# A change to a kernel

A Trainium2 kernel in Tile. Each change is traced through the code before it is run; then its result is given, and at the end why.

## The inputs

From the reference program:

~~~python
D_MODEL = 1024
BATCH = 1
SEQ = 256
DEPTH = 1
HEAD_DIM = 64
N_HEADS_FOX = 8
N_HEADS_DIL = 8
D_FOX = N_HEADS_FOX * HEAD_DIM
D_DIL = N_HEADS_DIL * HEAD_DIM
D_MIX = D_FOX + D_DIL
D_PROJ = 3 * D_FOX + 3 * D_DIL + N_HEADS_FOX
DIL_PATTERNS = ((128, 1), (512, 4), (2048, 16))
BLOCK = 128
ROPE_THETA = 10000.0
N_GROUPS = 4
EXPERTS_PER_GROUP = 8
N_EXPERTS = N_GROUPS * EXPERTS_PER_GROUP
TOP_K_INNER = 2
D_EXPERT = 512
EPS = 1e-6
NEG = -1e30
FORGET_BIAS_INIT = 3.0
CHUNK = 64
MIX_WIDTH = D_MODEL
LRU_WIDTH = MIX_WIDTH // 2
LRU_BLOCKS = 8
LRU_BLOCK = LRU_WIDTH // LRU_BLOCKS
CONV_WIDTH = 4
LRU_C = 8.0
ATT_WIDTH = MIX_WIDTH - LRU_WIDTH
ATT_HEADS = 8
ATT_HEAD_DIM = ATT_WIDTH // ATT_HEADS
LEFT_CHUNKS = 8
BAND_CHUNKS = LEFT_CHUNKS + 1
REL_CLIP = 128
MEM_LEN = 256
MEM_HEADS = 4
MEM_HEAD_DIM = D_MODEL // MEM_HEADS
PEER_HEADS = 8
N_KEYS = 128
N_EXPERTS_2 = N_KEYS * N_KEYS
PEER_TOPK = 16
PEER_KEY_DIM = 128
PEER_QUERY_DIM = 2 * PEER_KEY_DIM
PEER_BLOCK = 128
def setup_inputs(seed=0):
    out = dict(first_inputs(seed))
    for name, value in second_inputs(seed + 1).items():
        if name != "x":
            out[name + "_2"] = value
    return out
def setup_inputs(seed=0):
    import zlib
    import numpy as np
    out = dict(_drawn_inputs(seed))
    spreads = {}
    factors = {'q_norm_fox': 3.856,
     'k_norm_fox': 2.754,
     'k_norm_dil': 3.004,
     'b_router_group': 8.0,
     'b_router_expert': 4.252,
     'norm_mix_2': 2.795,
     'conv_b_2': 3.351,
     'gate_a_b_2': 8.0,
     'gate_x_b_2': 8.0,
     'norm_grp_a_2': 4.079,
     'norm_grp_b_2': 4.422,
     'norm_cross_2': 8.0,
     'norm_mem_2': 8.0,
     'norm_ffn_2': 23.165,
     'norm_final_2': 7.89}
    for name, (base, spread) in spreads.items():
        noise = np.random.default_rng([zlib.crc32(name.encode()), seed]).standard_normal(out[name].shape)
        drawn = base * np.exp(spread * noise) if base else spread * noise
        out[name] = __import__('jax').numpy.asarray(drawn.astype(out[name].dtype))
    for name, factor in factors.items():
        out[name] = (out[name] * factor).astype(out[name].dtype)
    return out
~~~

## The kernel

This version passes the check below. Parts that the changes do not touch are left out, as marked.

~~~python
from contextlib import ExitStack
import concourse.bass as bass
import concourse.tile as tile
from concourse import mybir
F32 = mybir.dt.float32
F32R = mybir.dt.float32r
BF = mybir.dt.bfloat16
F16 = mybir.dt.float16
I32 = mybir.dt.int32
U32 = mybir.dt.uint32
AF = mybir.ActivationFunctionType
OP = mybir.AluOpType
AX = mybir.AxisListType
PSUM = bass.MemoryType.PSUM
EPS = 1e-6
NEG = -1e30
CAP = 32
NSLOT = 3
NSLOT2 = 2
WL = 4
EXTRA = 4
EXTRA2 = 4
SPAN = (slice(0, 128), slice(128, 384))
def body(tc, A, out):
    nc = tc.nc
    pin = tc.keep_in_program_order
    V, S, G, T = nc.vector, nc.scalar, nc.gpsimd, nc.tensor
    es = ExitStack()
    pool = lambda **k: es.enter_context(tc.tile_pool(**k))
    keep = pool(name="keep", bufs=1)
    sm = pool(name="sm", bufs=3)
    weights = ExitStack()
    stream = weights.enter_context(tc.tile_pool(name="stream", bufs=NSLOT, side="right"))
    split = weights.enter_context(tc.tile_pool(name="split", bufs=4, side="right"))
    until = ExitStack()
    stream2 = until.enter_context(tc.tile_pool(name="stream2", bufs=NSLOT2, side="right"))
    psa = pool(name="psa", bufs=4, space=PSUM)
    banks = ExitStack()
    psb = banks.enter_context(tc.tile_pool(name="psb", bufs=4, space=PSUM))
    def bank(p="b", name=None):
        q = psa if p == "a" else psb
        return q.tile([128, 512], F32, name="ps" + p, tag="ps" + p)
    ring = [stream] * NSLOT + [stream2] * NSLOT2
    def new_slot(p=None):
        if p is None:
            p = ring.pop(0)
            if not hasattr(p, "tile"):
                return p
            ring.append(p)
        return p.tile([128, 2048], F32, name="slot", tag="slot")
    def keep_clock(n):
        ps = bank("b")
        for _ in range(n):
            pin(T.matmul(ps[:, 0:128], lhsT=onesq, rhs=onesq, start=True, stop=True))
    def half_slot(src, i, pieces=1):
        t = new_slot()
        n = 2048 // pieces
        for j in range(pieces):
            nc.sync.dma_start(out=t[:, j * n:(j + 1) * n], in_=src[i][:, j * n:(j + 1) * n])
        return t
    def slots(src):
        if isinstance(src, list):
            yield from src
            return
        for i in range(2):
            yield half_slot(src, i)
    x = keep.tile([128, 2, 1024], F32, name="x")
    col = keep.tile([128, A["col"].shape[1]], F32, name="col")
# ... lines 69 to 76 left out
    COL = {}
    at = 128
# ... lines 79 to 85 left out
    def new_parts():
        return [keep.tile([128, 8, 256], F32R, name=n, tag=n) for n in ("xh", "xl")]
    xh, xl = new_parts()
    onesq = keep.tile([128, 128], F32, name="onesq")
    G.memset(onesq, 1.0)
    R = keep.tile([128, 256], F32, name="R")
    sp8 = keep.tile([128, 4], F32, name="sp8")
    sm8 = keep.tile([128, 4], F32, name="sm8")
    def rsqrt(ms, scale, n):
        u = sm.tile([128, n], F32, tag="rs_u", name="rs_u")
        V.tensor_scalar(u, ms, scale, EPS, op0=OP.mult, op1=OP.add)
        y = sm.tile([128, n], F32, tag="rs_y", name="rs_y")
        S.activation(y, u, AF.Ln)
        S.activation(y, y, AF.Exp, scale=-0.5)
        a = sm.tile([128, n], F32, tag="rs_a", name="rs_a")
        V.tensor_tensor(a, y, y, op=OP.mult)
        V.tensor_tensor(a, a, u, op=OP.mult)
        V.tensor_scalar(a, a, -0.5, 1.5, op0=OP.mult, op1=OP.add)
        r = sm.tile([128, n], F32, tag="rs_r", name="rs_r")
        V.tensor_tensor(r, a, y, op=OP.mult)
        return r
    class InOrder:
        def __init__(self):
            self.last = None
        def __call__(self, ins):
            if self.last is not None:
                tc.add_manual_dep(ins.ins, self.last.ins.name, mybir.DependencyInfo(
                    mybir.DependencyClass.NoSync, mybir.DependencyReason.DATA), reason="in order")
            self.last = ins
            return ins
    class Steady:
        def __init__(self):
            self.order = InOrder()
        def __getattr__(self, name):
            return lambda *a, **k: self.order(getattr(V, name)(*a, **k))
    beside, beside2 = [], []
    def tick():
        for lane in (beside2, beside):
            while lane:
                try:
                    next(lane[0])
                    break
                except StopIteration:
                    lane.pop(0)
    def drain():
        while beside or beside2:
            tick()
    room = []
    def scratch(shape, dt, name):
        if room:
            p, bufs = room[-1]
            return p.tile(shape, dt, tag=name, name=name, bufs=bufs)
        return split.tile(shape, dt, tag="wh", name=name)
    class Norm:
        def __init__(self, gain, src=None):
            self.src = x if src is None else src
            self.gain = gain
            self.ss = sm.tile([128, 2, 2], F32, tag="ss", name="ss")
        def half(self, h, wait=0, p="b"):
            for _ in range(wait):
                yield
# ... lines 147 to 164 left out
        def whole(self):
            for h in range(2):
                for _ in self.half(h):
                    pass
        def factor(self):
            s = sm.tile([128, 2], F32, tag="ss1", name="ss1")
            V.tensor_tensor(s, self.ss[:, :, 0], self.ss[:, :, 1], op=OP.add)
            return rsqrt(s, 1.0 / 1024, 2)
    def hi_lo(src, hi, lo, sub, V=V):
        if sub in "VG":
            V.tensor_copy(hi, src)
        else:
            S.activation(hi, src, AF.Copy)
        (V if sub in "vV" else G).tensor_tensor(lo, src, hi, op=OP.subtract)
    def matmul3(ps, a, b, start, stop):
        T.matmul(ps, lhsT=a[0], rhs=b[0], start=start, stop=False)
        T.matmul(ps, lhsT=a[0], rhs=b[1], start=False, stop=False)
        T.matmul(ps, lhsT=a[1], rhs=b[0], start=False, stop=stop)
    def parts(w, i, sub, V=V):
        wh = split.tile([128, 512], F32R, tag="wh", name="wh")
        wl = split.tile([128, 512], F32R, tag="wl", name="wl", bufs=WL)
        hi_lo(w.rearrange("p (k n) -> p k n", k=4)[:, i], wh, wl, sub, V)
        return wh, wl
    def stream3(x2, w, k0, ps, start, stop, subs="vgvv", made=()):
        for i in range(4):
            tick()
            wh, wl = made[i] if i < len(made) else parts(w, i, subs[(k0 + i) % len(subs)])
            for t in range(2):
                tt = slice(t * 128, (t + 1) * 128)
                matmul3(ps[t], (x2[0][:, k0 + i, tt], x2[1][:, k0 + i, tt]), (wh, wl), start and i == 0, stop and i == 3)
    def proj3(x2, src, p="a", subs="vgvv"):
        ps = [bank(p), bank(p)]
        for h, w in enumerate(slots(src)):
            stream3(x2, w, 4 * h, ps, h == 0, h == 1, subs)
        return ps
    def projT(x2, src, evac, p="a", subs="vgvv", flush=False, later=False, V=V):
        s = list(slots(src))
        ps = [bank(p).rearrange("p (j n) -> p j n", j=2) for b in range(2)]
# ... lines 203 to 212 left out
        def take():
            for b in range(2):
                evac(b, ps[b])
            yield
# ... lines 217 to 221 left out
    def spread(r, f=None, out=None):
        d = split.tile([128, 2, 128], F32, tag="wh", name="diag")
        for t in range(2):
            V.tensor_scalar(d[:, t], ident, r[:, t:t + 1], 1.0 if f is None else f, op0=OP.mult, op1=OP.mult)
        for _ in range(2):
            yield
        ps = bank("b")
        for t in range(2):
            pin(T.matmul(ps[:, t * 128:(t + 1) * 128], lhsT=onesq, rhs=d[:, t], start=True, stop=True))
        V.tensor_copy(R if out is None else out, ps[:, 0:256])
    def across(R, parts=slice(None)):
        return R[parts, None, :].to_broadcast([128 if parts == slice(None) else 64, 2, 256])
    def attend(ap, pairs, qk, mask, v, evac, ready):
        def scores(pr):
            P = ap.tile([128, 2, 384], F32, tag="P", name="P")
            mx = sm.tile([128, 2, 2], F32, tag="mx", name="mx")
            l = sm.tile([128, 2, 2], F32, tag="l", name="l")
# ... lines 239 to 256 left out
        def values(pr, P):
            PT = ap.tile([128, 2, 2, 256], F32, tag="PT", name="PT")
# ... lines 259 to 273 left out
        PP = []
# ... lines 275 to 283 left out
    def group_out(o2, sq, gaincols, c, ps, sumsq):
        g = gaincols[:, c:c + 1]
        S.activation(o2[0][:, c, :], ps, AF.Copy, scale=g)
        V.scalar_tensor_tensor(o2[1][:, c, :], ps, g, o2[0][:, c, :], op0=OP.mult, op1=OP.subtract)
        if c % 4 == 0:
            S.activation(sumsq, ps, AF.Square)
        else:
            S.activation(sq, ps, AF.Square)
            G.tensor_tensor(sumsq, sumsq, sq, op=OP.add)
    def put_heads(pt, g, t, qz, kT):
        pv = pt.rearrange("p (j n) -> p j n", j=4)
        tt = slice(t * 128, (t + 1) * 128)
        if g == 0:
            S.activation(qz[0:64, 0, :, tt], pv[0:64], AF.Copy)
            V.tensor_copy(qz[64:128, 1, :, tt], pv[64:128])
        else:
            S.activation(kT[:, :, tt], pv, AF.Copy)
    def mix_part(o2, w, g, sumsq, norm, subs="vgvv", made=()):
        box = []
        def factor():
            for _ in range(2):
                yield
            pr = bank("b")
            for t in range(2):
                pin(T.matmul(pr[:, t:t + 1], lhsT=sumsq[:, t * 128:(t + 1) * 128], rhs=ones_c, start=True, stop=True))
            box.append(rsqrt(pr[:, 0:2], 1.0 / 512, 2))
# ... lines 310 to 320 left out
    def mixer1(norm1, norm2, tab2, wr, fox, done):
        with tc.tile_pool(name="m1o", bufs=1) as po:
            o2 = [po.tile([128, 8, 256], F32R, name=f"o2{i}") for i in range(2)]
            sumsq = [po.tile([128, 256], F32, name=f"sumsq{g}") for g in range(2)]
            rest = []
            heads1(norm1, norm2, tab2, wr, o2, sumsq, rest, fox)
            done()
            with tc.tile_pool(name="nrm1", bufs=2) as p:
                room.append((p, 2))
                mix_part(o2, rest, 1, sumsq[1], norm2)
                drain()
                room.pop()
    def heads1(norm1, norm2, tab2, wr, o2, sumsq, rest, fox):
        with ExitStack() as e:
            p1 = e.enter_context(tc.tile_pool(name="m1", bufs=1))
            p2 = e.enter_context(tc.tile_pool(name="m1w", bufs=2))
            tab = p1.tile([128, A["tab1"].shape[1]], F32, name="tab")
# ... lines 338 to 344 left out
            wf = [p1.tile([128, 8, 8], F32R, name=f"wf{i}") for i in range(2)]
            r = p1.tile([128, 2], F32, name="r")
            r2 = p1.tile([128, 2], F32, name="r2")
            def factors():
                V.tensor_copy(r, norm1.factor())
                V.tensor_tensor(r2, r, r, op=OP.mult)
                V.tensor_scalar(r2, r2, 1.0 / 64, None, op0=OP.mult)
                yield
            g8 = p1.tile([128, 4, 64], F32, name="g8")
            V.tensor_scalar(g8[:, 0::2], gains[:, 0::2], 0.125, None, op0=OP.mult)
            V.tensor_copy(g8[:, 1::2], gains[:, 1::2])
            cg = p1.tile([128, 2, 2, 2, 64], F32, name="cg")
            def softplus():
                lam = COL["lam"]
                l1, l2, l3 = [p1.tile([128, 4], F32, name=f"l{i}") for i in range(3)]
# ... lines 360 to 377 left out
            def router():
                for _ in range(4):
                    yield
                hi_lo(tab2[:, 32:320].rearrange("p (k n) -> p k n", k=8), wr[0], wr[1], "v")
            def rope_gains():
                for g in range(2):
                    for t in range(2):
                        yield
                        for h in range(2):
                            gg = g8[:, 2 + g, 32 * h:32 * h + 32]
                            G.tensor_tensor(cg[:, g, t, 0, 32 * h:32 * h + 32], gg, cos2[:, t], op=OP.mult)
                            G.tensor_tensor(cg[:, g, t, 1, 32 * h:32 * h + 32], gg, sin2[:, t], op=OP.mult)
            cq = p1.tile([128, 2, 2, 8, 2], F32, name="cq")
            G.memset(cq, 1.0)
            lf = p1.tile([128, 2, 8], F32, name="lf")
            def forget():
# ... lines 394 to 402 left out
                fT = split.tile([8, 256], F32, tag="wh", name="fT")
# ... lines 404 to 408 left out
                fx = sm.tile([128, 2, 8], F32, name="fx")
                for t in range(2):
                    V.scalar_tensor_tensor(fx[:, t], pst[:, 8 * t:8 * t + 8], r[:, t:t + 1], COL["b_forget"], op0=OP.mult, op1=OP.add)
                fa = sm.tile([128, 2, 8], F32, name="fa")
# ... lines 413 to 427 left out
            vv = p1.tile([128, 2, 2, 512], F32, name="vv")
            qaT = [new_slot(fox)[:66].rearrange("p (h n) -> p h n", h=8) for _ in range(2)]
            qz = p1.tile([128, 2, 4, 256], F32, name="qz")
            G.memset(qz[64:128, 0], 0.0)
            G.memset(qz[0:64, 1], 0.0)
            kT = p1.tile([128, 4, 256], F32, name="kT")
            def head_norm(ps, t):
                n = p2.tile([128, 8, 64], F32, tag="w1", name="hn")
                pv = ps.rearrange("p (h d) -> p h d", h=8)
                S.activation(n, pv, AF.Square)
                ss = sm.tile([128, 8], F32, tag="hss", name="hss")
                V.tensor_reduce(ss, n, axis=AX.X, op=OP.add)
                f = rsqrt(ss, r2[:, t:t + 1], 8)
                V.tensor_scalar(f, f, r[:, t:t + 1], None, op0=OP.mult)
                V.tensor_tensor(n, pv, f[:, :, None].to_broadcast([128, 8, 64]), op=OP.mult)
                return n
            def fox_qk(ps, g):
                qa = []
                for t in range(2):
                    n = head_norm(ps[t], t)
                    qa.append(p2.tile([128, 8, 66], F32, tag="w2", name="qa"))
# ... lines 449 to 463 left out
            def dil_qk(ps, g):
                rc = []
                for t in range(2):
                    n = head_norm(ps[t], t)
                    c = p2.tile([128, 8, 64], F32, tag="w2", name="rc")
# ... lines 469 to 484 left out
            def heads(g):
                if g == 0:
                    qk = lambda h: (qaT[0][:, h], qaT[1][:, h])
                else:
                    qk = lambda h: (qz[:, h % 2, h // 2], kT[:, h // 2])
                sq = p2.tile([128, 256], F32, tag="osq", name="osq", bufs=1)
                yield from attend(p2, [(2 * i, 2 * i + 1) for i in range(4)], qk, lambda h: (foxm, dilm)[g],
                              lambda h, kb: vv[:, g, kb, h * 64:h * 64 + 64],
                              lambda pr, ps: group_out(o2, sq, COL["out_norm"], 4 * g + pr[0] // 2, ps, sumsq[g]), ready[g])
                if g == 0:
                    ring[0:0] = [fox] * 2
# ... lines 496 to 523 left out
    def moe(norm, tab, wr, extra, norm2, more, after):
        nonlocal xh, xl
        with ExitStack() as e:
            p1 = e.enter_context(tc.tile_pool(name="moe", bufs=1))
            p2 = e.enter_context(tc.tile_pool(name="moew", bufs=2))
            iota = tab[:, 0:32]
            low = p1.tile([128, 4], F32, name="low")
            V.tensor_scalar(low, iota[:, 0:4], -64.0, None, op0=OP.add)
            triS = p1.tile([128, 128], BF, name="triS")
            onesb = p1.tile([128, 128], BF, name="onesb")
# ... lines 534 to 539 left out
            zT = split.tile([36, 256], F32, tag="wh", name="zT")
# ... lines 541 to 545 left out
            z = p1.tile([128, 2, 36], F32, name="z")
            for t in range(2):
                V.scalar_tensor_tensor(z[:, t], pz[:, 36 * t:36 * t + 36], r[:, t:t + 1], COL["b_router"], op0=OP.mult, op1=OP.add)
            xs = p1.tile([128, 2, 1024], F32, name="xs")
# ... lines 550 to 553 left out
            small = [a[:, 64 * i:64 * i + 64].rearrange("p (t n) -> p t n", t=2)
                     for a in (tab[:, 32:288], more.tile([128, 256], F32, name="small", tag="wr0", bufs=1)) for i in range(4)]
            mg = p1.tile([128, 2], F32, name="mg")
            V.tensor_reduce(mg, zg, axis=AX.X, op=OP.max)
            gi = p1.tile([128, 2, 4], F32, name="gi")
            for t in range(2):
                V.scalar_tensor_tensor(gi[:, t], zg[:, t], mg[:, t:t + 1], low, op0=OP.is_ge, op1=OP.mult)
            gm = p1.tile([128, 2], F32, name="gm")
# ... lines 562 to 567 left out
            dg = p1.tile([128, 2, 4], F32, name="dg")
            V.tensor_tensor(dg, zg, mg[:, :, None].to_broadcast([128, 2, 4]), op=OP.subtract)
            eg = p1.tile([128, 2, 4], F32, name="eg")
            S.activation(eg, dg, AF.Exp)
            pg = p1.tile([128, 2], F32, name="pg")
            V.tensor_reduce(pg, eg, axis=AX.X, op=OP.add)
            V.reciprocal(pg, pg)
            top = p1.tile([128, 2, 8], F32, name="top")
            tix = p1.tile([128, 2, 8], U32, name="tix")
# ... lines 577 to 579 left out
            tif = p1.tile([128, 2, 2], F32, name="tif")
# ... lines 581 to 586 left out
            Sb = p1.tile([128, 2, 32], BF, name="Sb")
# ... lines 588 to 599 left out
            def dispatch(q):
                e4 = slice(4 * q, 4 * q + 4)
                D = p2.tile([128, 2, 4, 32], F32, tag="D", name="D", bufs=1)
                V.tensor_tensor(D, iota[:, None, None, :].to_broadcast([128, 2, 4, 32]),
                                pm[:, :, e4, None].to_broadcast([128, 2, 4, 32]), op=OP.is_equal)
                return D
            D = dispatch(0)
            gt = p1.tile([128, 2, 2], F32, name="gt")
            d1 = p1.tile([128, 2], F32, name="d1")
            V.tensor_tensor(d1, top[:, :, 1], top[:, :, 0], op=OP.subtract)
            S.activation(d1, d1, AF.Exp)
            d2 = p1.tile([128, 2], F32, name="d2")
# ... lines 612 to 619 left out
            novi = p1.tile([1, 1], I32, name="novi")
            def past():
                ov = small[7]
                V.tensor_scalar(ov, ppv, float(CAP), None, op0=OP.is_ge)
                V.tensor_tensor(ov, ov, St, op=OP.mult)
                V.tensor_tensor(gov, ov, gw, op=OP.mult)
                ovs = p1.tile([128, 1], F32, name="ovs")
                V.tensor_reduce(ovs, ov.rearrange("p t n -> p (t n)"), axis=AX.X, op=OP.add)
                pov = bank("b")
                T.matmul(pov[:1, 0:1], lhsT=ovs, rhs=ones_c, start=True, stop=True)
                V.tensor_copy(novi, pov[:1, 0:1])
            ring.extend(keep.tile([128, 2048], F32, name="slot", tag=n) for n in ("xh", "xl"))
            for q in range(8):
# ... lines 633 to 638 left out
                if q:
                    D = dispatch(q)
                Dg = p2.tile([128, 2, 4, 32], F32, tag="Dg", name="Dg", bufs=1)
                G.tensor_tensor(Dg, D, gw[:, :, 4 * q:4 * q + 4, None].to_broadcast([128, 2, 4, 32]), op=OP.mult)
                xgT = p2.tile([128, 8, 128], F32, tag="xgT", name="xgT", bufs=1)
# ... lines 644 to 651 left out
                DgT = p2.tile([128, 2, 128], F32, tag="DgT", name="DgT", bufs=1)
# ... lines 653 to 666 left out
                hs = p2.tile([128, 512], F32, tag="hs", name="hs")
                S.activation(hs, pgu[0], AF.Silu)
                V.tensor_tensor(hs, hs, pgu[1], op=OP.mult)
                hT = p2.tile([128, 4, 128], F32, tag="hT", name="hT", bufs=1)
# ... lines 671 to 674 left out
                for h in range(2):
# ... lines 676 to 683 left out
                    ye = p2.tile([128, 512], F32, tag="hs", name="ye")
# ... lines 685 to 696 left out
    def overflow(p2, novi, gov, xs, norm, norm2, more):
        nov = nc.values_load(novi[0:1, 0:1], min_val=0, max_val=512)
        with tc.If(nov > 0):
            again = Norm(norm.gain, xs)
            again.whole()
            for ex in range(32):
# ... lines 703 to 715 left out
                for t in range(2):
                    hs = p2.tile([128, 512], F32, tag="hs", name="hs")
                    S.activation(hs, pg[t], AF.Silu)
                    V.tensor_tensor(hs, hs, pu[t], op=OP.mult)
                    hT = p2.tile([128, 4, 128], F32, tag="hT", name="hT", bufs=1)
# ... lines 721 to 732 left out
    def memory_kv(p1, p2, kT, vm):
# ... lines 734 to 737 left out
        rm = p1.tile([128, 2], F32, name="rm")
        V.tensor_copy(rm, n.factor())
        for _ in spread(rm):
            pass
        def chunk(c):
            if c < 2:
                projT((xh, xl), A["w_kv"][c], lambda b, ps:
                      V.tensor_tensor(kT[:, 4 * c + 2 * b:4 * c + 2 * b + 2], ps, across(R), op=OP.mult))
                return
            ps = proj3((xh, xl), A["w_kv"][c])
            for t in range(2):
                S.activation(vm[:, t, (c - 2) * 512:(c - 1) * 512], ps[t], AF.Copy, scale=rm[:, t:t + 1])
        return chunk
    def mixer2(norm1, norm2, ahead):
        with ExitStack() as e:
            p1 = e.enter_context(tc.tile_pool(name="m2", bufs=1))
            p2 = e.enter_context(tc.tile_pool(name="m2w", bufs=2))
            act = InOrder()
            bias = p1.tile([128, 8, 384], F32, name="bias")
            gaw = p1.tile([128, 2, 4, 128], F32, name="gaw")
            nc.sync.dma_start(out=gaw, in_=A["gates"].rearrange("p (g c n) -> p g c n", g=2, c=4))
            r2 = p1.tile([128, 2], F32, name="r2")
            R8 = p1.tile([128, 256], F32, name="R8")
            def factors():
                yield
                r = norm1.factor()
                V.tensor_copy(r2, r)
                yield from spread(r)
            xp = p1.tile([128, 4, 259], F32, name="xp")
            gT = p1.tile([128, 4, 256], F32, name="gT")
            qz = p1.tile([128, 2, 4, 256], F32, name="qz")
            def zeros():
                pin(V.memset(xp[:, :, 0:3], 0.0))
                yield
                pin(G.memset(qz[64:128, 0], 0.0))
                pin(G.memset(qz[0:64, 1], 0.0))
            kT = p1.tile([128, 4, 256], F32, name="kT")
            vv = p1.tile([128, 2, 512], F32, name="vv")
            o2 = [p1.tile([128, 8, 256], F32R, name=f"o2{i}") for i in range(2)]
            sumsq = [p1.tile([128, 256], F32, name=f"sumsq{g}") for g in range(2)]
            def lru():
                xc = p1.tile([128, 4, 256], F32, name="xc")
                ri = p1.tile([128, 2, 4, 256], F32, name="ri")
                rg, ig = ri[:, 0], ri[:, 1]
                th = p1.tile([128, 4, 256], F32, name="th")
                cw = COL["conv_w"].rearrange("p (c j) -> p c j", c=4)
                def gate(c):
                    ps = bank("b")
                    for g in range(2):
                        pin(T.matmul(ps[:, g * 256:(g + 1) * 256], lhsT=gaw[:, g, c, :], rhs=xc[:, c, :], start=True, stop=True))
                    act(S.activation(rg[:, c], ps[:, 0:256], AF.Sigmoid, bias=COL["ga_b"][:, c:c + 1]))
                    act(S.activation(ig[:, c], ps[:, 256:512], AF.Sigmoid, bias=COL["gx_b"][:, c:c + 1]))
# ... lines 790 to 818 left out
                for c in range(4):
                    V.tensor_tensor_scan(xc[:, c], rg[:, c], th[:, c], 0.0, op0=OP.mult, op1=OP.add)
                    ya = p2.tile([128, 256], F32, tag="ya", name="ya")
# ... lines 822 to 825 left out
            sq = p1.tile([128, 256], F32, name="osq")
# ... lines 827 to 830 left out
            def take(c, b, ps):
                bb = slice(2 * b, 2 * b + 2)
                if c == 0:
                    V.tensor_tensor(xp[:, bb, 3:259], ps, across(R), op=OP.mult)
                elif c == 1:
                    V.tensor_tensor(gT[:, bb], ps, across(R), op=OP.mult)
                elif c == 2:
                    for u in range(2):
                        half = slice(64 * u, 64 * u + 64)
                        V.tensor_tensor(qz[half, u, bb], ps[half], across(R8, half), op=OP.mult)
                else:
                    V.tensor_tensor(kT[:, bb], ps, across(R), op=OP.mult)
            M2 = ("vgvv", "gvgv", "gGVGVGVG", "VGVvgvvg")
            def preload():
                yield
                pin(S.preload_act_table_set("natural_log_exp_and_others"))
# ... lines 847 to 869 left out
    def cross(norm1, kT, vm, norm2):
        with ExitStack() as e:
            p1 = e.enter_context(tc.tile_pool(name="cr", bufs=1))
            p2 = e.enter_context(tc.tile_pool(name="crw", bufs=2))
            qT = p1.tile([128, 8, 256], F32, name="qT")
            o2 = [p1.tile([128, 8, 256], F32R, name=f"o2{i}") for i in range(2)]
            def head(h):
# ... lines 877 to 882 left out
                mx = sm.tile([128, 2], F32, tag="cmx", name="cmx")
                V.tensor_reduce(mx, pv, axis=AX.X, op=OP.max, negate=True)
                P = p2.tile([128, 2, 256], F32, tag="cP", name="cP")
                l = sm.tile([128, 2], F32, tag="cl", name="cl")
# ... lines 887 to 897 left out
                PT = p2.tile([128, 2, 256], F32, tag="cPT", name="cPT")
# ... lines 899 to 907 left out
            def factors():
                yield
                yield from spread(norm1.factor(), 0.0625)
# ... lines 911 to 916 left out
            for h in range(2):
# ... lines 918 to 922 left out
                for c in range(2):
                    stream3(o2, w[c], 4 * h, pp[c], h == 0, h == 1, made=() if c else made)
                    if h == 1:
                        for t in range(2):
                            V.tensor_tensor(x[:, t, c * 512:(c + 1) * 512], x[:, t, c * 512:(c + 1) * 512], pp[c][t], op=OP.add)
                        beside.append(norm2.half(c, 1))
    def peer(norm1):
        with ExitStack() as e:
            p1 = e.enter_context(tc.tile_pool(name="pe", bufs=1))
            act = p1.tile([128, 128, 256], F32, name="act")
            lend = [act[:, 64:96].rearrange("p a b -> p (a b)"), act[:, 96:128].rearrange("p a b -> p (a b)")]
            at = [0, 0]
            def tmp(n, r):
                at[r] += n
                assert at[r] <= 8192
                return lend[r][:, at[r] - n:at[r]]
            io128, io16 = COL["io128"], COL["io16"]
            ident16 = p1.tile([128, 128], F16, name="ident16")
            V.tensor_copy(ident16, ident)
            iop = p1.tile([128, 1], F32, name="iop")
            second = p1.tile([128, 2, 128], F16, name="second")
            first = p1.tile([128, 256], F32, name="first")
            gate = p1.tile([128, 256], F32, name="gate")
            rows = p1.tile([128, 256], U32, name="rows")
            e2 = ExitStack()
            p2 = e2.enter_context(tc.tile_pool(name="pew", bufs=1))
# ... lines 949 to 954 left out
            def factors():
                yield
                yield from spread(norm1.factor())
            beside.append(factors())
            for c in range(4):
                projT((xh, xl), A["w_query"][c], lambda b, ps, c=c:
                      V.tensor_tensor(qT[:, 4 * c + 2 * b:4 * c + 2 * b + 2], ps, across(R), op=OP.mult),
                      later=c == 0)
            room.pop()
            for k in range(0, 8, 2):
                xs = split.tile([128, 2, 256], F32, tag="wh", name="xs")
                V.tensor_tensor(xs, xh[:, k:k + 2], xl[:, k:k + 2], op=OP.add)
                V.tensor_tensor(xs, xs, across(R), op=OP.mult)
                hi_lo(xs, xh[:, k:k + 2], xl[:, k:k + 2], "v")
            eq = eqf.rearrange("p (h a b) -> p h a b", h=8, a=16)
# ... lines 970 to 979 left out
            s8 = p1.tile([128, 2, 8], F32, name="s8")
            steady = Steady()
            def top16(src, n, vals, idx):
                steady.max(vals[:, 0:8], src)
                yield n
                steady.max_index(idx[:, 0:8], vals[:, 0:8], src)
                yield n
                steady.match_replace(out=mr[:, 0:n], in_to_replace=vals[:, 0:8], in_values=src, imm_value=-3.0e38)
                yield n
                steady.max(vals[:, 8:16], mr[:, 0:n])
                yield n
                steady.max_index(idx[:, 8:16], vals[:, 8:16], mr[:, 0:n])
                yield n
            def scores():
                for t in range(2):
                    sc = scs[t].rearrange("p (j n) -> p j n", j=16)
                    for c in range(4):
                        ps = bank("b")
                        for j in range(4):
                            for u in range(2):
                                T.matmul(ps[64 * u:64 * u + 64, j * 128:(j + 1) * 128],
                                         lhsT=qT[:, 4 * c + j, t * 128 + 64 * u:t * 128 + 64 * u + 64],
                                         rhs=skT[:, (4 * c + j) * 128:(4 * c + j + 1) * 128], start=True, stop=True)
                        S.activation(sc[:, 4 * c:4 * c + 4], ps.rearrange("p (j n) -> p j n", j=4), AF.Copy)
            def choose():
                for t in range(2):
# ... lines 1006 to 1025 left out
                    for i in range(2):
                        for b in range(0, 8, 2):
# ... lines 1028 to 1030 left out
                            yield 512
                            steady.tensor_tensor(eq[:, hs], eq[:, hs], ih[:, hs, i, None, :].to_broadcast([128, 2, 16, 16]), op=OP.mult)
                            yield 512
                            steady.tensor_reduce(sel[t][:, i, hs], eq[:, hs], axis=AX.X, op=OP.add)
                            yield 512
                    steady.tensor_copy(second[:, t], sel[t][:, 1].rearrange("p h n -> p (h n)"))
                    steady.tensor_tensor(dd[:, t], t16, t16[:, :, 0:1].to_broadcast([128, 8, 16]), op=OP.subtract)
                for _ in range(3):
                    yield 1024
                pin(S.activation(dd, dd, AF.Exp))
                for _ in range(3):
                    yield 1024
                steady.tensor_reduce(s8, dd, axis=AX.X, op=OP.add)
                steady.reciprocal(s8, s8)
                steady.tensor_tensor(dd, dd, s8[:, :, :, None].to_broadcast([128, 2, 8, 16]), op=OP.mult)
                for _ in range(3):
                    yield 1024
                ps = [bank("b"), bank("b")]
                for t in range(2):
                    tt = slice(t * 128, (t + 1) * 128)
                    for i in range(2):
                        pin(T.transpose(ps[0][:, 256 * i + 128 * t:256 * i + 128 * t + 128], sel[t][:, i].rearrange("p h n -> p (h n)"), ident))
                    pin(T.transpose(ps[1][:, tt], dd[:, t].rearrange("p h n -> p (h n)"), ident))
                yield 1024
                steady.tensor_copy(first, ps[0][:, 0:256])
                steady.tensor_copy(gate, ps[1][:, 0:256])
                steady.tensor_scalar(fr, ps[0][:, 256:512], 2.0, None, op0=OP.mult)
                steady.scalar_tensor_tensor(fr, first, 128.0, fr, op0=OP.mult, op1=OP.add)
                steady.tensor_copy(bit, first)
                yield 1024
                steady.tensor_scalar(bit, bit, 1, None, op0=OP.bitwise_and)
                steady.tensor_copy(odd, bit)
                steady.scalar_tensor_tensor(rows, odd, -127.0, fr, op0=OP.mult, op1=OP.add)
            def paced(steps, most):
                n = 0
                for w in steps:
                    n += w + 58
                    while n >= most:
                        n -= most
                        yield
            def up(c, subs, V=V):
                projT((xh, xl), A["expert_u"][c], lambda b, ps:
                      S.activation(act[:, 4 * c + 2 * b:4 * c + 2 * b + 2], ps, AF.Copy), "a", subs, V=V)
            def tokens(s):
                return [128 * (s // 32) + 32 * j + s % 32 for j in range(4)]
            table = A["expert_v"].rearrange("c h p (two n) -> (c h p two) n", two=2)
            held, made = {}, {}
            def gather(s):
                held[s] = []
                for i, t in enumerate(tokens(s)):
                    if i % 2 == 0:
                        w = new_slot()
                    half = w[:, i % 2 * 1024:(i % 2 + 1) * 1024]
                    G.indirect_dma_start(out=half, out_offset=None, in_=table,
                                         in_offset=bass.IndirectOffsetOnAxis(ap=rows[:, t:t + 1], axis=0),
                                         bounds_check=16383, oob_is_err=False)
                    held[s].append(half)
            def pick(s):
                ts = tokens(s)
                pb = bank("b")
                for j, t in enumerate(ts):
                    T.matmul(pb[:, j * 128:(j + 1) * 128], lhsT=ident16[:, t % 128:t % 128 + 1].to_broadcast([128, 128]),
                             rhs=second[:, t // 128], start=True, stop=True)
                hot = p3.tile([128, 4, 128], F32, tag="hot", name="hot")
                V.tensor_scalar(hot, pb.rearrange("p (j n) -> p j n", j=4), iop, None, op0=OP.is_equal)
                pe = bank("b")
                for j, t in enumerate(ts):
                    T.matmul(pe[:, j * 128:(j + 1) * 128], lhsT=hot[:, j], rhs=act[:, :, t], start=True, stop=True)
                d = sm.tile([128, 4], F32, tag="d", name="d")
                for j, t in enumerate(ts):
                    one = pe[:, j * 128:(j + 1) * 128]
                    V.scalar_tensor_tensor(one, io128, first[:, t:t + 1], one, op0=OP.is_equal, op1=OP.mult, accum_out=d[:, j:j + 1])
                S.activation(d, d, AF.Gelu_apprx_tanh)
                z = Z[s % 3]
                V.tensor_tensor(z[:, :, 31], d, gate[:, ts[0]:ts[3] + 1:32], op=OP.mult)
                made[s] = z
            def add(s, py):
                z, m = made.pop(s), s % 32
                for h in range(2):
                    for j, v in enumerate(held[s]):
                        T.matmul(py[h][32 * j:32 * j + 32], lhsT=z[:, j, 31 - m:63 - m], rhs=v[:, h * 512:(h + 1) * 512],
                                 start=m == 0, stop=m == 31)
                del held[s]
            ss = p1.tile([128, 2, 2], F32, name="ssf")
            def finish(t, h, ps):
                half = slice(512 * h, 512 * h + 512)
                xc = x[:, t, half]
                V.tensor_tensor(xc, ps, xc, op=OP.add)
                junk = p3.tile([128, 512], BF, tag="hot", name="junk")
                S.activation(junk, xc, AF.Square, accum_out=ss[:, t, h:h + 1])
                V.tensor_tensor(xc, xc, nf[:, half], op=OP.mult)
                if h == 1:
                    s1 = sm.tile([128, 1], F32, tag="ssf1", name="ssf1")
                    V.tensor_tensor(s1, ss[:, t, 0:1], ss[:, t, 1:2], op=OP.add)
                    r = rsqrt(s1, 1.0 / 1024, 1)
                    S.activation(x[:, t, 0:512], x[:, t, 0:512], AF.Copy, scale=r)
                    V.tensor_scalar(x[:, t, 512:1024], x[:, t, 512:1024], r, None, op0=OP.mult)
                    for o in (slice(0, 512), slice(512, 1024)):
                        nc.sync.dma_start(out=out[t * 128:(t + 1) * 128, o], in_=x[:, t, o])
            jk = split.tile([128, 128], F32, tag="wh", name="jk")
            V.scalar_tensor_tensor(jk, ident, 1.0, io128, op0=OP.mult, op1=OP.mult, accum_out=iop)
            scores()
            beside.append(paced(choose(), 620))
            for c in range(32):
                if c == 24:
                    drain()
                up(c, "gv" if c < 20 else "vgvv", steady if c < 20 else V)
            weights.close()
            e2.close()
            ring[:] = [e.enter_context(tc.tile_pool(name="rows", bufs=4, side="right", reuse_waits="tile"))] * 4
            ring.extend(keep.tile([128, 2048], F32, name="slot", tag=n) for n in ("xh", "xl"))
            p3 = e.enter_context(tc.tile_pool(name="pick", bufs=2, reuse_waits="tile"))
            nf = e.enter_context(tc.tile_pool(name="gain", bufs=1, side="right", reuse_waits="tile")).tile([128, 1024], F32, name="nf")
            nc.sync.dma_start(out=nf, in_=A["norm_final"])
            Z = [p3.tile([128, 4, 64], F32, name=f"Z{i}", bufs=1) for i in range(3)]
            for z in Z:
                V.memset(z, 0.0)
            AHEAD = 2
            for s in range(AHEAD):
                gather(s)
                pick(s)
            for s in range(64):
                if s + AHEAD < 64:
                    gather(s + AHEAD)
                    pick(s + AHEAD)
                if s % 32 == 0:
                    py = [bank("a") for h in range(2)]
                add(s, py)
                if s % 32 == 31:
                    for h in range(2):
                        finish(s // 32, h, py[h])
    S.preload_act_table_set("natural_log_exp_and_others")
    norms = [Norm(COL[n]) for n in ("norm_mix", "norm_ffn", "norm_mix_2", "norm_cross", "norm_ffn_2")]
    with ExitStack() as e:
        with tc.tile_pool(name="more", bufs=EXTRA, side="right") as more, tc.tile_pool(name="fox", bufs=2, side="right") as fox:
            ring.extend([more] * EXTRA)
            tab2 = more.tile([128, A["tab2"].shape[1]], F32, name="tab2", bufs=1)
            wr = [more.tile([128, 8, 36], F32R, name=f"wr{i}", tag=f"wr{i}", bufs=1) for i in range(2)]
            late = ExitStack()
            def done():
                ring.extend([late.enter_context(tc.tile_pool(name="more2", bufs=EXTRA2, side="right"))] * EXTRA2)
            def after():
                ring[:] = [p for p in ring if p is stream or p is stream2]
                return [list(slots(A["w_in_2"][c])) for c in range(1)]
            mixer1(norms[0], norms[1], tab2, wr, fox, done)
            pm = e.enter_context(tc.tile_pool(name="memkv", bufs=1))
            kT = pm.tile([128, 8, 256], F32, name="kTm")
            vm = pm.tile([128, 2, 1024], F32, name="vm")
            ring.extend([kT.rearrange("p a b -> p (a b)"), vm.rearrange("p a b -> p (a b)")])
            ahead = moe(norms[1], tab2, wr, lambda p1, p2: memory_kv(p1, p2, kT, vm), norms[2], more, after)
            late.close()
        room.append((e.enter_context(tc.tile_pool(name="nrm2", bufs=2)), 2))
        mixer2(norms[2], norms[3], ahead)
        cross(norms[3], kT, vm, norms[4])
        room.pop()
    until.close()
    ring[:] = [stream] * NSLOT
    peer(norms[4])
    banks.close()
    es.close()
def layout(inputs):
    import numpy as np
    f = lambda n: np.asarray(inputs[n])
    A = {}
    def halves(a):
        return a.reshape(*a.shape[:-1], 2, 2048).swapaxes(-2, -3)
    def pack(w):
        k, n = w.shape
        return halves(w.reshape(k // 128, 128, n // 512, 512).transpose(2, 1, 0, 3).reshape(n // 512, 128, -1))
    def cols(v, n):
        return v.reshape(n, 128).T
    def rep(v):
        return np.broadcast_to(v.reshape(1, -1), (128, v.size))
    A["x"] = f("x")[0]
    bd = f("conv_w_2")[0]
# ... lines 1206 to 1214 left out
        np.ones((128, 1), np.float32), rep(np.arange(128, dtype=np.float32)), rep(np.arange(16, dtype=np.float32))], axis=1)
# ... lines 1216 to 1239 left out
        A[n] = halves(f(n)[0].reshape(8, 4, 4, 2, 128, 512).transpose(0, 2, 4, 3, 1, 5).reshape(8, 4, 128, 4096))
# ... lines 1241 to 1263 left out
def kernel(**inputs):
    import concourse.bacc as bacc
    from concourse.bass_utils import run_bass_kernel_spmd
    nc = bacc.Bacc("TRN2", target_bir_lowering=False, num_devices=1)
    arrays = layout(inputs)
    aps = {n: nc.dram_tensor(f"in_{n}_dram", a.shape, mybir.dt.from_np(a.dtype), kind="ExternalInput").ap()
           for n, a in arrays.items()}
    out = nc.dram_tensor("out_0_dram", (256, 1024), F32, kind="ExternalOutput").ap()
    with tile.TileContext(nc) as tc:
        body(tc, aps, out)
    r = run_bass_kernel_spmd(nc, [{f"in_{n}_dram": a for n, a in arrays.items()}], core_ids=[0])
    return r.results[0]["out_0_dram"].reshape(1, 256, 1024)
~~~

## The check

Each version is built for the chip and then run in the instruction-level simulator with its race detector on. The run must end, and the outputs must be finite and agree with the reference within bounds. A version can fail by a data race, a semaphore race, a deadlock, NaN or inf, wrong values, a read of memory that it has not written, or a refusal by the build. The simulator fills memory that was never written with NaN and refuses most reads of bytes that still belong to an earlier tile. Tile gives a tile its slot at its first write; tiles of one tag take their slots in the order in which the code first writes them, while other ready work may be reordered; a deadlock over slots is found when the kernel is built. The race detector takes semaphore waits and drains, with what follows from them, as order. Queue order serves between TensorE's matmuls and transposes, except in the row-tile case below; on another engine it does not order a compute instruction's write after an earlier compute instruction's read, whatever the distance. It also counts as data races, when nothing orders them, two engines on one PSUM bank and 32-partition quadrant, reads included; two matmuls from different row tiles of one tiling mode into one bank and quadrant; and two Pool instructions in which different Q7 cores both read or both write the same 16 partitions, the cores being counted from each operand's start partition. A wait on an engine's compute instruction covers its earlier compute instructions. Most reads of SBUF or PSUM bytes last written under another tensor's name are refused, padding included.

## Change 1, to the kernel above

~~~diff
--- before.py
+++ after.py
@@ -965,7 +965,8 @@
                 xs = split.tile([128, 2, 256], F32, tag="wh", name="xs")
                 V.tensor_tensor(xs, xh[:, k:k + 2], xl[:, k:k + 2], op=OP.add)
                 V.tensor_tensor(xs, xs, across(R), op=OP.mult)
-                hi_lo(xs, xh[:, k:k + 2], xl[:, k:k + 2], "v")
+                order = [a[:, k:k + 2].rearrange("p k (t g j) -> p (k t) j g", t=2, j=4) for a in (xh, xl)]
+                hi_lo(xs.rearrange("p k (t j g) -> p (k t) j g", t=2, j=4), *order, "v")
             eq = eqf.rearrange("p (h a b) -> p h a b", h=8, a=16)
             mr = eqf[:, 512:768]
             v16 = tmp(256, 1).rearrange("p (j n) -> p j n", j=16)
@@ -1074,45 +1075,60 @@
             def tokens(s):
                 return [128 * (s // 32) + 32 * j + s % 32 for j in range(4)]
             table = A["expert_v"].rearrange("c h p (two n) -> (c h p two) n", two=2)
-            held, made = {}, {}
+            held, bits, ones, ds, cols = {}, {}, {}, {}, {}
             def gather(s):
                 held[s] = []
-                for i, t in enumerate(tokens(s)):
-                    if i % 2 == 0:
-                        w = new_slot()
-                    half = w[:, i % 2 * 1024:(i % 2 + 1) * 1024]
-                    G.indirect_dma_start(out=half, out_offset=None, in_=table,
+                for t in tokens(s):
+                    w = new_row()
+                    G.indirect_dma_start(out=w, out_offset=None, in_=table,
                                          in_offset=bass.IndirectOffsetOnAxis(ap=rows[:, t:t + 1], axis=0),
                                          bounds_check=16383, oob_is_err=False)
-                    held[s].append(half)
+                    held[s].append(w)
+            def prepare(s):
+                pb = bank("b")
+                for j, t in enumerate(tokens(s)):
+                    pin(T.matmul(pb[:, j * 128:(j + 1) * 128], lhsT=ident16[:, t % 128:t % 128 + 1].to_broadcast([128, 128]),
+                                 rhs=second[:, t // 128], start=True, stop=True))
+                a = act[:, :, 4 * s:4 * s + 4]
+                part = p3.tile([128, 3, 128, 4], BF, tag="part", name="part")
+                rest = p3.tile([128, 128, 4], F32, tag="rest", name="rest", bufs=1)
+                hot = p3.tile([128, 4, 128], BF, tag="hot", name="hot")
+                pin(S.activation(part[:, 0], a, AF.Copy))
+                pin(V.tensor_scalar(hot, pb.rearrange("p (j n) -> p j n", j=4), iop, None, op0=OP.is_equal))
+                pin(V.tensor_tensor(rest, a, part[:, 0], op=OP.subtract))
+                pin(S.activation(part[:, 1], rest, AF.Copy))
+                bits[s] = hot, part, rest
+            def leave(s):
+                hot, part, rest = bits[s]
+                pin(V.tensor_tensor(part[:, 2], rest, part[:, 1], op=OP.subtract))
             def pick(s):
+                hot, part, _ = bits.pop(s)
+                pe = bank("b")
+                for j in range(4):
+                    for i in range(3):
+                        pin(T.matmul(pe[:, j * 128:(j + 1) * 128], lhsT=hot[:, j], rhs=part[:, i, :, j], start=i == 0, stop=i == 2))
+                ones[s] = pe
+            def select(s):
+                pe = ones.pop(s)
+                d = sm.tile([128, 4], F32, tag="d", name="d")
+                for j, t in enumerate(tokens(s)):
+                    one = pe[:, j * 128:(j + 1) * 128]
+                    pin(V.scalar_tensor_tensor(one, io128, first[:, t:t + 1], one, op0=OP.is_equal, op1=OP.mult, accum_out=d[:, j:j + 1]))
+                pin(S.activation(d, d, AF.Gelu_apprx_tanh))
+                ds[s] = d
+            def weigh(s):
                 ts = tokens(s)
-                pb = bank("b")
-                for j, t in enumerate(ts):
-                    T.matmul(pb[:, j * 128:(j + 1) * 128], lhsT=ident16[:, t % 128:t % 128 + 1].to_broadcast([128, 128]),
-                             rhs=second[:, t // 128], start=True, stop=True)
-                hot = p3.tile([128, 4, 128], F32, tag="hot", name="hot")
-                V.tensor_scalar(hot, pb.rearrange("p (j n) -> p j n", j=4), iop, None, op0=OP.is_equal)
-                pe = bank("b")
-                for j, t in enumerate(ts):
-                    T.matmul(pe[:, j * 128:(j + 1) * 128], lhsT=hot[:, j], rhs=act[:, :, t], start=True, stop=True)
-                d = sm.tile([128, 4], F32, tag="d", name="d")
-                for j, t in enumerate(ts):
-                    one = pe[:, j * 128:(j + 1) * 128]
-                    V.scalar_tensor_tensor(one, io128, first[:, t:t + 1], one, op0=OP.is_equal, op1=OP.mult, accum_out=d[:, j:j + 1])
-                S.activation(d, d, AF.Gelu_apprx_tanh)
-                z = Z[s % 3]
-                V.tensor_tensor(z[:, :, 31], d, gate[:, ts[0]:ts[3] + 1:32], op=OP.mult)
-                made[s] = z
+                cols[s] = Z[s % len(Z)]
+                pin(V.tensor_tensor(cols[s][:, :, 31], ds.pop(s), gate[:, ts[0]:ts[3] + 1:32], op=OP.mult))
             def add(s, py):
-                z, m = made.pop(s), s % 32
+                z, m = cols.pop(s), s % 32
                 for h in range(2):
                     for j, v in enumerate(held[s]):
-                        T.matmul(py[h][32 * j:32 * j + 32], lhsT=z[:, j, 31 - m:63 - m], rhs=v[:, h * 512:(h + 1) * 512],
-                                 start=m == 0, stop=m == 31)
+                        pin(T.matmul(py[h][32 * j:32 * j + 32], lhsT=z[:, j, 31 - m:63 - m], rhs=v[:, h * 512:(h + 1) * 512],
+                                     start=m == 0, stop=m == 31))
                 del held[s]
             ss = p1.tile([128, 2, 2], F32, name="ssf")
-            def finish(t, h, ps):
+            def finish(t, h, ps, nf):
                 half = slice(512 * h, 512 * h + 512)
                 xc = x[:, t, half]
                 V.tensor_tensor(xc, ps, xc, op=OP.add)
@@ -1137,28 +1153,32 @@
                 up(c, "gv" if c < 20 else "vgvv", steady if c < 20 else V)
             weights.close()
             e2.close()
-            ring[:] = [e.enter_context(tc.tile_pool(name="rows", bufs=4, side="right", reuse_waits="tile"))] * 4
-            ring.extend(keep.tile([128, 2048], F32, name="slot", tag=n) for n in ("xh", "xl"))
             p3 = e.enter_context(tc.tile_pool(name="pick", bufs=2, reuse_waits="tile"))
-            nf = e.enter_context(tc.tile_pool(name="gain", bufs=1, side="right", reuse_waits="tile")).tile([128, 1024], F32, name="nf")
-            nc.sync.dma_start(out=nf, in_=A["norm_final"])
-            Z = [p3.tile([128, 4, 64], F32, name=f"Z{i}", bufs=1) for i in range(3)]
+            rowp = e.enter_context(tc.tile_pool(name="rows", bufs=8, side="right", reuse_waits="tile"))
+            free = [keep.tile([128, 2, 1024], F32, name="slot", tag=n) for n in ("xh", "xl")]
+            def new_row():
+                turn.append(turn.pop(0))
+                return rowp.tile([128, 1024], F32, tag="row", name="row") if turn[-1] is None else turn[-1]
+            turn = [None] * 8 + [w[:, i] for w in free for i in range(2)]
+            Z = [p3.tile([128, 4, 64], F32, name=f"Z{i}", bufs=1) for i in range(4)]
             for z in Z:
                 V.memset(z, 0.0)
-            AHEAD = 2
-            for s in range(AHEAD):
-                gather(s)
-                pick(s)
-            for s in range(64):
-                if s + AHEAD < 64:
-                    gather(s + AHEAD)
-                    pick(s + AHEAD)
+            steps = ((gather, 2), (prepare, 3), (pick, 2), (leave, 3), (select, 2), (weigh, 1))
+            nf = None
+            for s in range(-3, 64):
+                for f, ahead in steps:
+                    if 0 <= s + ahead < 64 and (s + ahead) >= 0:
+                        f(s + ahead)
+                if s < 0:
+                    continue
                 if s % 32 == 0:
                     py = [bank("a") for h in range(2)]
                 add(s, py)
                 if s % 32 == 31:
+                    nf = rowp.tile([128, 1024], F32, tag="row", name="row")
+                    nc.sync.dma_start(out=nf, in_=A["norm_final"])
                     for h in range(2):
-                        finish(s // 32, h, py[h])
+                        finish(s // 32, h, py[h], nf)
     S.preload_act_table_set("natural_log_exp_and_others")
     norms = [Norm(COL[n]) for n in ("norm_mix", "norm_ffn", "norm_mix_2", "norm_cross", "norm_ffn_2")]
     with ExitStack() as e:
~~~

### Trace

1. The diff, hunk by hunk.
- `peer`: `hi_lo` now writes `xh`/`xl` through a permuted view of the 256 tokens.
- `gather`: one `[128,1024]` row per token from `new_row()`.
- `prepare`: bank `pb`; tiles `part` (BF, 2 buffers), `rest` (F32, 1), `hot` (BF, 2).
- `leave`: writes `part[:, 2]`. `pick`: three BF matmuls per token into `pe`. `select`: `d`. `weigh`: column 31 of a `Z`.
- `add` is pinned; `finish` takes `nf` as an argument.
- Pools: `rows` is 8 x 4 KiB; `free` holds two tiles under tags `xh` and `xl`; `gain` is gone; there are four `Z`; `nf` uses tag `row`; the loop runs from -3 with offsets.

2. Permutation: does position 4s+j hold token `tokens(s)[j]`? The source view splits the index as (t j g), so it is 128t+32j+g. The destination splits as (t g j), so it is 128t+4g+j. With s=32t+g the destination is 4s+j and the source is 128*(s//32)+32j+s%32. For s=0 the tokens are 0,32,64,96; for s=33 they are 129,161,193,225, at 132..135. This matches `act[:, :, 4*s:4*s+4]`.

3. Is the view legal? In both tensors k steps 256 and t steps 128, so (k t) merges into four steps of 128. The operand is `[128,4,4,32]`, partition plus three free dims, the rank of `D` in `dispatch`. With `sub="v"`, `S.activation` writes hi and `V.tensor_tensor` writes lo; both sides carry one shape. `xs` has already summed the old `xh` and `xl`, so rewriting them in another order loses nothing.

4. Does any other reader expect natural order? `qT` is projected before the rewrite. `scores` reads `qT`, and `rows`, `first`, `gate` and `second` come from it, indexed by t. Only `up` reads the permuted `xh`/`xl`, and it fills `act`. The new `pick` is the only printed consumer of `act`'s tokens. `choose` is partly left out; its printed lines take nothing from `xh`. The mixed indexing is consistent.

5. First trips of the schedule. s=-3: `prepare(0)`, `leave(0)`. s=-2: `gather(0)`, `prepare(1)`, `pick(0)`, `leave(1)`, `select(0)`. s=-1: `gather(1)`, `prepare(2)`, `pick(1)`, `leave(2)`, `select(1)`, `weigh(0)`. s=0: `gather(2)`, `prepare(3)`, `pick(2)`, `leave(3)`, `select(2)`, `weigh(1)`, `add(0)`. All three planes of `part` are written a trip before their matmul. End: s=60 prepares 63; s=61 gathers, picks and selects 63; s=62 weighs it; s=63 adds it. No dictionary key is missing.

6. Could slots of `pick` deadlock? `part(s+3)` needs `part(s+1)` free, whose last reader `pick(s+1)` ran one trip earlier. `rest(s+3)`, with one buffer, needs `leave(s+2)`, also one trip earlier. `hot(s+3)` needs `pick(s+1)`. `d` has three buffers and two live. `Z` has four and two live. Every release precedes its waiter in the code, so pinning adds no backward edge.

7. `junk` shares tag `hot`. At s=31, `hot(34)` is live and `hot(33)` was ended by `pick(33)`. The first `junk` takes that slot, is written by one activation, and releases it; the second can take it again from the free pool. `hot(35)` follows. Size 512 x 2 B equals 4 x 128 x 2 B. No cycle appears, since neither junk needs `pick(34)`.

8. Rows: `turn` has 12 entries, three steps' worth. Steps 0 and 1 modulo 3 use `rowp`; step 2 modulo 3 uses the four halves of `free`. At trip s the held rows are s, s+1, s+2, and `gather(s+2)` reuses the rows of s-1, whose `add` was issued a trip earlier. Tile orders that overwrite behind the matmul. `free` tiles are 8 KiB, the size of the old `xh`, and are first written by `gather(2)`, after `up` has read the old ones. Each half is written before its `add` reads it.

9. Does `nf` disturb the eight row slots? At s=31, step 33 holds four, 32 sits in `free`, and 31's four end with `add(31)`. `nf` takes one. `gather(34)` takes three and its fourth waits on `finish(0, ...)`, which needs only `add(31)` and `nf`. That closes. At s=63 no gather remains; 61's slots serve. The DMA writes all 1024 columns before `nf[:, half]` is read.

10. Numerics of `pick`. `part0=bf16(a)`, `rest=a-part0`, `part1=bf16(rest)`, `part2=bf16(rest-part1)`: three 8-bit pieces cover about 24 bits. `hot` is 0 or 1, exact in BF, and products accumulate in fp32 PSUM. `rest` is F32 and mixed input dtypes are converted to fp32 inside the Vector engine, so no value is lost. The moving operand `part[:, i, :, j]` steps four elements along the row, `[128,128]`, legal.

11. PSUM: `start` at i=0 for column group j clears the bank's bits, as the Trainium skill's PSUM page states, but not data. Groups run one after another, j complete before j+1, so none loses a partial sum. `pb` and `pe` take two of four `psb` banks per trip and end at the `hot` write and `select`. `py` uses `psa`, two banks at a time. `add` still uses K=128, so its four outputs are column tiles, not row tiles.

12. Same-buffer hazards: `leave` on V reads `part[:, 1]` written by S, and overwrites nothing that T still reads, as `pick(s+3)` is the first reader. `weigh` rewrites column 31 of a `Z` last read by `add` four steps back; other columns stay at the memset zeros. Tile makes these waits.

13. Space. Old `pick`+`gain`: 4096+3072+4096=11264. New `pick`: `part` 6144, `rest` 2048, `hot` 2048, `Z` 4096, total 14336. Growth is 3072 B; `rows` stays 32768. Known: `act` 131072, `x` 8192, xh/xl 16384, `onesq` 512, `R` 1024, rows 32768, pick 14336, large `p1` tiles 3840, sum 208128 of about 212,800. That leaves about 4,700 for `col`, `sm` and small tiles. `col`'s width is in the left-out `layout`; at 450 to 500 columns it is about 1.9 KiB, and `sm`'s tags at three buffers about 1.6 KiB. It seems to fit narrowly, but the total cannot be formed.

14. Weighing: no ordering, slot or index fault was met. The riskiest new access is `act[:, :, 4*s:4*s+4]` against natural-order `first` and `gate`, closed by the `order` view. The remaining doubt is the narrow SBUF total. The forecast is a pass, with a build refusal for space as the main alternative.

Verdict before the run: it passes the check (chance of passing: 80 in 100).

### Result

The version passed the check. It also gave the right result on a Trainium2 chip.

## Why change 1 passed

A near version deadlocked:

~~~text
DeadlockException: Deadlock detected!
Tile slot_18718 (needed by I-18844, InstDMACopy from kernel.py::1083) is waiting for a slot of tag 'xh' of pool 'keep' (bufs=1); all of that tag's slots are held by slot_18717.
Tile slot_18720 (needed by I-18850, InstDMACopy from kernel.py::1083) is waiting for a slot of tag 'xl' of pool 'keep' (bufs=1); all of that tag's slots are held by slot_18719.
Tile row_19061 (needed by I-19064, InstDMACopy from kernel.py::1083) is waiting for a slot of tag 'row' (without tag= or offset=, a tile's tag is its name) of pool 'rows' (bufs=8); all of that tag's slots are held by row_18894, row_18898, row_18902, row_18906, row_18951, row_18955, row_18959, row_18963.
[cut]
~~~

From that version to this one:

~~~diff
--- before.py
+++ after.py
@@ -1156,9 +1156,9 @@
             p3 = e.enter_context(tc.tile_pool(name="pick", bufs=2, reuse_waits="tile"))
             rowp = e.enter_context(tc.tile_pool(name="rows", bufs=8, side="right", reuse_waits="tile"))
-            rest_of = [keep.tile([128, 2, 1024], F32, name="slot", tag=n)[:, i] for n in ("xh", "xl") for i in range(2)]
+            free = [keep.tile([128, 2, 1024], F32, name="slot", tag=n) for n in ("xh", "xl")]
             def new_row():
                 turn.append(turn.pop(0))
                 return rowp.tile([128, 1024], F32, tag="row", name="row") if turn[-1] is None else turn[-1]
-            turn = [None] * 8 + rest_of
+            turn = [None] * 8 + [w[:, i] for w in free for i in range(2)]
             Z = [p3.tile([128, 4, 64], F32, name=f"Z{i}", bufs=1) for i in range(4)]
             for z in Z:
~~~

The change could most easily have broken in how many tiles are made under tags `xh` and `xl`. `keep` has `bufs=1`, so each tag has one slot. The passing code calls `keep.tile` once per tag in `free`, and `[w[:, i] for w in free for i in range(2)]` only slices those two tiles into four rows. Two halves of one tile can be live together.

The near version put the call inside both loops: `keep.tile(...)[:, i] for n in ("xh", "xl") for i in range(2)`. That makes four tiles, two per tag, and uses half of each. The message names both pairs: slot_18718 waits for `xh` held by slot_18717, and slot_18720 for `xl` held by slot_18719.

By the code, `gather(2)` writes all four rows. The first tile stays in `turn` and is last used by step 62 (62 mod 3 = 2), so its release lies far behind the gather that waits for it. `add(2)` needs every row of its step, so the pinned matmuls stop. The wait for row_19061, with all eight `row` slots held, is likely a consequence.

The deciding rule comes from the code (`bufs=1`) and the message. No program was built from the near version, so nothing reached a chip. The passing version was right on the chip.

The trace in hindsight. Step 8 decided it, using step 1's "two tiles under tags `xh` and `xl`". It followed the twelve-row rotation and first writes, but never set the count of tiles per tag against `bufs=1`, the near version's fault; step 14 named the `order` view instead.

Step 9 is false at "needs only `add(31)` and `nf`". The multiply by `nf` rewrites `xc`, so it also follows the `junk` square, which needs a `hot` slot freed by `pick(33)`. That was issued earlier, so its conclusion stands.

Step 13 guessed `col`'s width; its 208128 recounts correctly, and the build settles the space doubt. Step 4 rested partly on left-out lines of `choose`. It is false at "The new `pick` is the only printed consumer": `prepare` reads `act`, through `act[:, :, 4 * s:4 * s + 4]`, and `pick` reads only the pieces in `part`. Its conclusion on the token order stands.

To carry over. When a change makes tiles in a list comprehension, count the `tile()` calls per tag against `bufs`. Where one buffer is to serve as several rows that stay in rotation, check that it is allocated once and then sliced.
